# A change to a kernel

A Trainium2 kernel in raw Bass. Each change is traced through the code before it is run; then its result is given, and at the end why.

## The inputs

From the reference program:

~~~python
D_MODEL = 1024
BATCH = 1
SEQ = 512
DEPTH = 2
DEC_BATCH = 8
DEC_SEQ = 1
PAST_LEN = 2048
PAGE_SIZE = 128
N_MIXERS = 2
N_GMLP = (DEPTH + 1) // 2
N_ATT = DEPTH // 2
CHUNK = 128
GMLP_WIDTH = 2 * D_MODEL
GMLP_GROUPS = 8
GMLP_GROUP_DIM = GMLP_WIDTH // GMLP_GROUPS
N_HEADS = 16
HEAD_DIM = D_MODEL // N_HEADS
N_KV_HEADS = 4
GROUP = N_HEADS // N_KV_HEADS
IDX_HEADS = 8
IDX_DIM = 64
TOPK_MAX = 256
Q_BLOCK = 128
ROPE_THETA = 10000.0
IDX_SCALE = (IDX_DIM ** -0.5) * (IDX_HEADS ** -0.5)
ATT_SIZES = (N_HEADS * HEAD_DIM, N_KV_HEADS * HEAD_DIM, N_KV_HEADS * HEAD_DIM,
             IDX_HEADS * IDX_DIM, IDX_DIM, IDX_HEADS)
ATT_PROJ = sum(ATT_SIZES)
PEER_HEADS = 8
N_KEYS = 128
N_EXPERTS = N_KEYS * N_KEYS
PEER_TOPK = 16
PEER_KEY_DIM = 256
PEER_HALF = PEER_KEY_DIM // 2
PEER_BLOCK = 128
EPS = 1e-6
kernel_name = "gmlp_dsa_peer_hybrid_step"
~~~

The reference program's inputs, by name, type and shape:

~~~text
x_prompt: float32 [1, 512, 1024]
x_sample: float32 [8, 1, 1024]
cache_k: float32 [1, 160, 128, 4, 64]
cache_v: float32 [1, 160, 128, 4, 64]
cache_idx_k: float32 [1, 160, 128, 64]
page_table: int32 [8, 16]
norm_mix_g: float32 [2, 1024]
norm_ffn_g: float32 [2, 1024]
gmlp_w_in: float32 [1, 1024, 4096]
gmlp_v_g: float32 [1, 2048]
gmlp_w_s: float32 [1, 8, 128, 128]
gmlp_b_s: float32 [1, 8, 128]
gmlp_w_out: float32 [1, 2048, 1024]
att_w_in: float32 [1, 1024, 2120]
att_q_norm_g: float32 [1, 64]
att_k_norm_g: float32 [1, 64]
att_idx_k_norm_g: float32 [1, 64]
att_w_out: float32 [1, 1024, 1024]
peer_w_q: float32 [2, 1024, 2048]
peer_sub_k1: float32 [2, 128, 128]
peer_sub_k2: float32 [2, 128, 128]
peer_u: float32 [2, 16384, 1024]
peer_v: float32 [2, 16384, 1024]
~~~

## The kernel

This version passes the check below. Parts that the changes do not touch are left out, as marked.

~~~python
import math
from contextlib import ExitStack
import numpy as np
import concourse.bass as bass
from concourse import mybir
F32 = mybir.dt.float32
F32R = mybir.dt.float32r
BF16 = mybir.dt.bfloat16
U32 = mybir.dt.uint32
I32 = mybir.dt.int32
ALU = mybir.AluOpType
ACT = mybir.ActivationFunctionType
AX = mybir.AxisListType.X
P = 128
D = 1024
KC = D // P
TP, TS = 512, 8
T = TP + TS
HT = T // 2
# ... lines 20 to 25 left out
NHEAD, NKV, HD, IH = 16, 4, 64, 8
# ... lines 27 to 34 left out
LOW = -3.0e38
PHASES = [("v_in", VT), ("u_in", VT), ("w_out", VT), ("q0", HTN), ("s0", NK), ("y0", NK),
          ("att", 20), ("ao", 8), ("q1", HTN), ("s1", NK), ("y1", NK)]
BASE = {}
# ... lines 39 to 51 left out
        self.at = 0
    def up(self, by=1):
        self.at = self.at + by
        return by
# ... lines 56 to 60 left out
PAST, PAGES, NPOOL = 2048, 16, 160
SK = PAST + 1
UNIT = 4
NU = PAGES // UNIT
# ... lines 65 to 70 stand in the diff
    stop_slab = N_SLABS if layers == 2 else BASE["att"]
    es = ExitStack()
    with es:
        def sem(name):
            return es.enter_context(nc.semaphore(name))
        START = 16512
        def at(name, shape, dt, offset):
            assert offset + int(np.prod(shape[1:])) * mybir.dt.size(dt) <= 212800, (name, offset)
            return nc.alloc_sbuf_tensor_at(name, shape, dt, offset=START + offset)
        place = [0]
        def sb(name, shape, dt=F32):
# ... lines 82 to 85 left out
        h_at = place[0]
# ... lines 87 to 92 left out
        ident = sb("ident", [P, P])
# ... lines 94 to 99 left out
        rstd = sb("rstd", [P, T])
        top = place[0]
        def region(start=None):
            p = [top if start is None else start]
            def take(name, shape, dt=F32):
                t = at(name, shape, dt, p[0])
                p[0] += (int(np.prod(shape[1:])) * mybir.dt.size(dt) + 31) // 32 * 32
                take.end = p[0]
                return t
            take.end = p[0]
            return take
        take = region()
# ... lines 112 to 131 left out
        take = region()
# ... lines 133 to 154 left out
        HG = TG // 2
# ... lines 156 to 160 left out
        take = region()
# ... lines 162 to 165 left out
        end_y = take.end
        take = region()
        kiT = take("kiT", [P, T])
# ... lines 169 to 175 stand in the diff
        qA = take("qA", [P, 8, T])
        wi_tok = take("wi_tok", [P, 4, IH])
        mx = take("mx", [P, 64])
        nmx = take("nmx", [P, 64])
# ... lines 180 to 186 stand in the diff
        sinT = take("sinT", [P, T])
        rot = take("rot", [P, P])
# ... lines 189 to 195 stand in the diff
        after_tiles = take.end
        again_take = region(t_at)
        prob = [again_take(f"prob{r}", [P, 512]) for r in range(2)]
# ... lines 199 to 205 stand in the diff
        again = take("again", [P, 3])
# ... lines 207 to 226 stand in the diff
        gate_d = [nc.dram_tensor(f"gate_d{l}", [NG, P, NK, TG], F32).ap() for l in range(2)]
        raw_loaded = [sem(f"raw_loaded{r}") for r in range(4)]
        hi_done, lo_done, slab_done = sem("hi_done"), sem("lo_done"), sem("slab_done")
# ... lines 230 to 242 left out
        dve_step, act_step = sem("dve_step"), sem("act_step")
# ... lines 244 to 259 left out
        prep_done, prep_taken = sem("prep_done"), sem("prep_taken")
# ... lines 261 to 274 stand in the diff
        kv_out = sem("kv_out")
# ... lines 276 to 282 stand in the diff
                sp.dma_start(raw[r][:], a["slabs"][n].rearrange("p (c m) -> p c m", c=KC)).then_inc(
                    raw_loaded[r], 16)
            sp.dma_start(x[:], a["xT"]).then_inc(loaded, 16)
            for r in range(4):
                load(r, r)
            def next_load(q, r):
                sp.wait_ge(hi_done, q * 4 + (r - 3))
                sp.wait_ge(lo_done, q * 4 + (r - 3))
# ... lines 291 to 295 left out
            def peer_loads(l, last):
# ... lines 297 to 312 left out
                for b in range(4):
                    steps(12)
                    q1 = done[0] // 4
                    with sp.Fori(q1, q1 + P // HG // 4, 1) as q:
                        for r in range(4):
                            step(q, r)
                            if r % 2:
                                half = q * 4 + (b * P // HG - 4 * q1 + r + H0)
# ... lines 321 to 323 left out
                store_gates(NG - 1, 0, 2 * (H0 + TP // HG) + 4)
                steps(NK - done[0])
                loads(BASE[f"s{l}"] + NK + 4, last)
            def page(b, u, j):
                return sp.value_load(table[0:1, bass.ds(b * PAGES + u * UNIT + j, 1)], min_val=0, max_val=NPOOL - 1)
            loads(4, BASE["s0"] + 4)
            peer_loads(0, min(stop_slab, BASE["ao"] + 4))
# ... lines 331 to 354 stand in the diff
        @block.tensor
        def _(pe):
            def slab(n, r, par, m_hi, m_lo, start=True, stop=True, free=None):
# ... lines 358 to 361 left out
                for c in range(KC):
# ... lines 363 to 433 left out
            def peer(l):
# ... lines 435 to 484 left out
                base = BASE[f"y{l}"]
# ... lines 486 to 497 left out
            def attention():
                base = BASE["att"]
# ... lines 500 to 529 left out
                for b in range(4):
                    pe.transpose(misc[:, 2, b * IH:(b + 1) * IH], wiT[0:IH, b * P:(b + 1) * P], ident[0:IH, 0:IH])
                pe.matmul(misc[0:HD, 3, 0:TS], sel8[:], wiT[0:IH, TP:T], start=True, stop=True).then_inc(prep_done, 1)
                for j in range(2):
                    for b, (t0, w) in enumerate(BLOCK):
                        bank = misc[0:w, j, b * P:(b + 1) * P] if b < 4 else acc[0:w, 0, 0, j * P:(j + 1) * P]
# ... lines 536 to 588 stand in the diff
                    if i >= 2:
                        pe.wait_ge(log_taken, i - 1)
                    pe.matmul(acc[:, 0, i % 2, 0:(b + 1) * P], qA[p0:p0 + HD, h // 2, b * P:(b + 1) * P],
                              kT2[p0:p0 + HD, h // 4, 0:(b + 1) * P], start=True, stop=True).then_inc(log_done, 1)
                def turn(i):
                    b, h = divmod(i, NHEAD)
# ... lines 595 to 603 left out
                def pv(i):
# ... lines 605 to 608 left out
                    for k in range(b + 1):
                        last = pe.matmul(misc[:, i % 2, 0:HD], probT[i % 2][:, k, :],
                                         v_tok[:, k, (h // 4) * HD:(h // 4 + 1) * HD], start=k == 0, stop=k == b)
                    last.then_inc(pv_done, 1)
                for b in range(4):
                    for h in range(NHEAD + 2):
                        i = b * NHEAD + h
                        if h < NHEAD:
                            log_of(i)
                        if 1 <= h <= NHEAD:
# ... lines 619 to 624 stand in the diff
                        last = pe.transpose(acc[:, 1, k // 4, (k % 4) * P:(k % 4 + 1) * P], o_tok[:, k * P:(k + 1) * P],
# ... lines 626 to 665 stand in the diff
            peer(0)
# ... lines 667 to 674 left out
        def _(act):
# ... lines 676 to 760 left out
            def peer(l):
# ... lines 762 to 785 left out
                for b, (t0, w) in enumerate(BLOCK):
# ... lines 787 to 802 left out
                    if b < 4:
                        C0 = b * P // TG
                        q1 = done[0] // 4
                        with act.Fori(q1, q1 + P // HG // 4, 1) as q:
                            for r in range(4):
# ... lines 808 to 811 left out
                                half = q * 4 + (C0 * 2 - 4 * q1 + r + H0)
# ... lines 813 to 854 left out
            def attention():
                base = BASE["att"]
# ... lines 857 to 875 left out
                act.dma_start(outs["kiT"], kiT[0:HD]).then_inc(kv_out, 16)
                act.wait_ge(prep_done, 2)
                act.activation(v_tok[:, 0:4, :].rearrange("p b (j f) -> p j b f", j=2),
# ... lines 879 to 901 stand in the diff
                    act.wait_ge(nmx_done, i + 1)
                    act.activation(prob[i % 2][:, 0:n], prob[i % 2][:, 0:n], ACT.Exp, bias=nmx[:, i:i + 1],
                                   scale=HD ** -0.5, accum_out=psums[:, i:i + 1]).then_inc(exp_done, 1)
                def take_turned(i):
                    b = i // NHEAD
# ... lines 907 to 909 left out
                    act.activation(probT[i % 2][:, 0:b + 1, :], acc[:, 1, i % 2, 0:(b + 1) * P].rearrange(
                        "p (k t) -> p k t", t=P), ACT.Copy).then_inc(pT_done, 1)
                for b in range(4):
                    for h in range(NHEAD + 1):
                        i = b * NHEAD + h
                        if h < NHEAD:
# ... lines 916 to 918 left out
                    for k in range(2):
# ... lines 920 to 940 stand in the diff
                act.wait_ge(act_step, step.at)
                act.activation(h_hi[:, :, TP:T], oS[:], ACT.Copy).then_inc(oS_done, 1)
                plain("ao")
            peer(0)
# ... lines 945 to 951 stand in the diff
# ... lines 952 to 956 left out
        def _(dve):
# ... lines 958 to 1178 left out
            def attention():
                base = BASE["att"]
# ... lines 1181 to 1216 left out
                for s in range(20):
# ... lines 1218 to 1220 left out
                    src = acc[:, par, :, 0:HT]
# ... lines 1222 to 1233 left out
                    if kind not in ROPED:
                        dve.tensor_copy(halves(dest[kind](j)), src).then_inc(acc_free_dve, 1)
# ... lines 1236 to 1238 left out
                dve.wait_ge(rope_done, 20)
# ... lines 1240 to 1248 stand in the diff
                                    qA[odd * HD:(odd + 1) * HD, h // 2, TP:T]).then_inc(dve_step, step.up())
                for p in range(2):
                    for kk in range(2):
                        dve.tensor_copy(knew[kk * HD:(kk + 1) * HD, p, :],
                                        kT2[kk * HD:(kk + 1) * HD, 2 * p + kk, TP:T]).then_inc(dve_step, step.up())
                dve.wait_ge(dve_step, step.at)
                dve.sem_inc(qM_ready, 1)
# ... lines 1256 to 1265 stand in the diff
                    dve.wait_ge(relu_done, i + 1)
                    if h:
                        dve.wait_ge(idx_added, i)
                        dve.scalar_tensor_tensor(idxs[:, b, 0:n], relu[i % 2][:, 0:n], wi_tok[:, b, h:h + 1],
                                                 idxs[:, b, 0:n], ALU.mult, ALU.add).then_inc(idx_added, 1)
                    else:
                        dve.tensor_scalar(idxs[:, b, 0:n], relu[i % 2][:, 0:n], wi_tok[:, b, h:h + 1], None,
                                          ALU.mult).then_inc(idx_added, 1)
                dve.wait_ge(idx_added, 3 * IH)
# ... lines 1275 to 1278 left out
                for _ in range(KEEP_P // 8):
                    for b in range(1, 4):
                        dve.max(m8[:, b - 1, :], idxs[:, b, 0:(b + 1) * P]).then_inc(dve_step, step.up())
                    dve.wait_ge(dve_step, step.at)
                    for b in range(1, 4):
                        keys = idxs[:, b, 0:(b + 1) * P]
                        dve.match_replace(keys, m8[:, b - 1, :], keys, LOW).then_inc(dve_step, step.up())
                    dve.wait_ge(dve_step, step.at)
                for b in range(1, 4):
                    keys = idxs[:, b, 0:(b + 1) * P]
# ... lines 1289 to 1298 stand in the diff
                    dve.wait_ge(log_done, i + 1)
                    if i >= 2:
                        dve.wait_ge(ptr_done, i - 1)
                    dve.tensor_tensor_reduce(out=prob[i % 2][:, 0:n], in0=acc[:, 0, i % 2, 0:n], in1=idxs[:, b, 0:n],
                                             scale=1.0, scalar=LOW, op0=ALU.add, op1=ALU.max,
                                             accum_out=mx[:, i:i + 1]).then_inc(log_taken, 1)
                    dve.wait_ge(log_taken, i + 1)
                    dve.tensor_scalar(nmx[:, i:i + 1], mx[:, i:i + 1], -(HD ** -0.5), None, ALU.mult).then_inc(
# ... lines 1307 to 1315 left out
                for b in range(4):
# ... lines 1317 to 1324 left out
                    for k in range(2):
                        dve.wait_ge(oT_hi, 2 * b + k + 1)
                        part = h_hi[:, 4 * k:4 * k + 4, b * P:(b + 1) * P]
# ... lines 1328 to 1357 stand in the diff
                for m in range(8):
                    dve.wait_ge(slab_done, BASE["ao"] + m + 1)
                    dve.tensor_tensor(halves(x[:, m, :]), halves(x[:, m, :]), acc[:, m % 2, :, 0:HT], ALU.add).then_inc(
# ... lines 1361 to 1371 left out
        def _(pool):
# ... lines 1373 to 1389 left out
            def peer(l):
# ... lines 1391 to 1393 left out
                def gate_low(half, t0, par, first=False):
                    shape = [P, HG, P]
# ... lines 1396 to 1457 left out
def rotary():
    f = np.float32
    half = HD // 2
# ... lines 1461 to 1467 left out
def layout(i, layers=2):
# ... lines 1469 to 1481 left out
    keys = np.stack([np.asarray(i[n])[l].T for l in range(2) for n in ("peer_sub_k1", "peer_sub_k2")], 1)
    gains = np.stack([np.asarray(i[n])[l].reshape(KC, P).T for l in range(2) for n in ("norm_mix_g", "norm_ffn_g")], 1)
    s, t = np.arange(P)[:, None], np.arange(P)[None, :]
    arrays = {
# ... lines 1486 to 1492 left out
        "mbias": np.asarray(i["gmlp_b_s"])[0].reshape(-1),
        "wsT": ws.transpose(2, 0, 1),
        "wdiag": np.broadcast_to(ws[:, 0, 0][None, :, None], (TS, GROUPS, TS)),
        "wcaus": (s <= t).astype(f),
        "weye": np.eye(TS, dtype=f),
        "subk": keys,
    }
# ... lines 1500 to 1507 stand in the diff
            "again": g,
# ... lines 1509 to 1519 stand in the diff
    import concourse.bacc as bacc
# ... lines 1521 to 1523 left out
    a = {n: nc.dram_tensor(f"{n}_in", v.shape, mybir.dt.from_np(v.dtype), kind="ExternalInput").ap()
# ... lines 1525 to 1534 left out
~~~

## The check

Each version is built for the chip and then run in the instruction-level simulator with its race detector on. The run must end, and the outputs must be finite and agree with the reference within bounds. A version can fail by a data race, a semaphore race, a deadlock, NaN or inf, wrong values, a read of memory that it has not written, or a refusal by the build. The simulator fills memory that was never written with NaN and refuses most reads of bytes that still belong to an earlier tile.

## Change 1, to the kernel above

~~~diff
--- before.py
+++ after.py
@@ -65,6 +65,9 @@
 UK = UNIT * P
 IDX_SCALE = (HD ** -0.5) * (IH ** -0.5)
 KEEP_P, KEEP_S = 128, 256
+LANES = P // TS
+DIGITS = 32 // 4 + 3
+STEPS = NU * TS
 OUT = -1.0e30
 def build(nc, a, outs, layers=2):
     LAST_L = layers - 1
@@ -169,7 +172,6 @@
         wiT = take("wiT", [P, T])
         qi_at = take.end
         qiT = take("qiT", [P, 4, T])
-        score8 = at("score8", [TS, SK], F32, qi_at)
         kT2 = take("kT2", [P, NKV, T])
         vA = take("vA", [P, 2, T])
         v_tok = take("v_tok", [P, NB, 2 * P])
@@ -180,7 +182,7 @@
         psums = take("psums", [P, 64])
         rinv = take("rinv", [P, 64])
         m8 = take("m8", [P, 3, 8])
-        qiM = take("qiM", [HD, TS * (HD + 8)])
+        qiM = take("qiM", [P, TS * (HD + 8)])
         assert take.end >= sq_at + 4 * KC * T
         t_at = take.end
         cosT = take("cosT", [P, T])
@@ -189,7 +191,7 @@
         headones = take("headones", [P, P])
         traw = [take(f"traw{r}", [P, T]) for r in range(2)]
         sqh = [take(f"sqh{r}", [P, T]) for r in range(2)]
-        ra = take("ra", [P, T])
+        ra = rstd
         rb = take("rb", [P, T])
         ms_h = take("ms_h", [P, T])
         rms_h = take("rms_h", [P, T])
@@ -199,7 +201,7 @@
         probT = [again_take(f"probT{r}", [P, 4, P]) for r in range(2)]
         o_tok = again_take("o_tok", [P, D])
         pT_s = again_take("pT_s", [P, PAGES, P])
-        assert again_take.end <= after_tiles
+        take = region(max(after_tiles, again_take.end))
         relu = prob
         idxs = take("idxs", [P, 4, 512])
         cbias = take("cbias", [P, P])
@@ -207,20 +209,35 @@
         sel8 = take("sel8", [8, HD])
         e64 = take("e64", [HD, TS])
         e8 = take("e8", [P, TS])
-        e8T = take("e8T", [TS, P])
-        wiB = take("wiB", [HD, TS])
+        lanes = take("lanes", [P, 11], U32)
+        lane_step = take("lane_step", [P, 3])
+        lane_sum = take("lane_sum", [P, P])
+        digit = take("digit", [P, 1], U32)
+        bits = take("bits", [P, 1], U32)
+        trial = take("trial", [P, 1], U32)
+        flip = take("flip", [P, 1], U32)
+        limit = take("limit", [P, 1], U32)
+        hit = take("hit", [P, 1])
+        count = take("count", [P, 1])
+        need = take("need", [P, 1])
+        cutoff = take("cutoff", [P, 2])
         knew = take("knew", [P, 2, TS])
         pnew = take("pnew", [P, TS])
         pnewT = take("pnewT", [TS, P])
         oS = take("oS", [P, 8, TS])
         smx = take("smx", [P, 4])
         table = take("table", [1, TS * PAGES], I32)
-        unit = [take(f"unit{r}", [P, 2, UK]) for r in range(4)]
+        unit = [take(f"unit{r}", [P, UNIT, 2 * P + HD]) for r in range(4)]
         qM = take("qM", [P, 2, TS * (P + 16)])
-        logits_at = take.end
         logits = take("logits", [P, SK])
-        relu_s = at("relu_s", [HD, SK], F32, logits_at)
-        end_a = take.end
+        h_take = region(h_at)
+        relu_s = h_take("relu_s", [HD, SK])
+        score = h_take("score", [P, SK])
+        behind = h_take("behind", [P, SK])
+        wiB = h_take("wiB", [HD, TS, LANES])
+        passed = h_take("passed", [P, SK], BF16)
+        tied = at("tied", [P, SK], F32, h_at)
+        assert h_take.end <= h_at + 2 * 4 * KC * T
         acc = es.enter_context(nc.psum_tensor("acc", [P, 2, 2, 512], F32))
         misc = es.enter_context(nc.psum_tensor("misc", [P, 4, 512], F32))
         act_d = [nc.dram_tensor(f"act_d{l}", [NK, P, T], F32).ap() for l in range(2)]
@@ -261,14 +278,14 @@
         idx_done, relu_done, idx_added = sem("idx_done"), sem("relu_done"), sem("idx_added")
         unit_loaded = [sem(f"unit_loaded{r}") for r in range(4)]
         unit_used = sem("unit_used")
-        s_idx_done, s_relu_done = sem("s_idx_done"), sem("s_relu_done")
+        s_new_done, s_relu_done = sem("s_new_done"), sem("s_relu_done")
         s_score_done, s_score_taken = sem("s_score_done"), sem("s_score_taken")
-        s_log_done, s_log_taken = sem("s_log_done"), sem("s_log_taken")
+        s_log_taken = sem("s_log_taken")
         log_done, log_taken, nmx_done = sem("log_done"), sem("log_taken"), sem("nmx_done")
         exp_done, ptr_done, pT_done, pv_done = sem("exp_done"), sem("ptr_done"), sem("pT_done"), sem("pv_done")
         o_done, oT_done, oT_hi, oT_lo = sem("o_done"), sem("oT_done"), sem("oT_hi"), sem("oT_lo")
-        mask_ready, bias_done, bias_taken = sem("mask_ready"), sem("bias_done"), sem("bias_taken")
-        s_top = sem("s_top")
+        hit_ready, behind_loaded = sem("hit_ready"), sem("behind_loaded")
+        digit_done = sem("digit_done")
         s_max_done, s_exp_done, s_prob_done = sem("s_max_done"), sem("s_exp_done"), sem("s_prob_done")
         s_ptr_done, s_pT_done = sem("s_ptr_done"), sem("s_pT_done")
         s_pv_done, oS_done = sem("s_pv_done"), sem("oS_done")
@@ -276,7 +293,7 @@
         vout = sem("vout")
         block = es.enter_context(nc.Block())
         N_CONST = 11
-        N_ATT = 11
+        N_ATT = 13
         @block.sync
         def _(sp):
             def load(n, r):
@@ -331,24 +348,16 @@
             if layers == 2:
                 sp.wait_ge(att_loaded, 16 * N_ATT)
                 with sp.Fori(0, NU, 1) as u:
-                    for b in range(TS):
-                        r = b % 4
+                    for b in range(0, TS, 2):
                         sp.wait_ge(unit_used, u * TS + (b + 1))
                         for j in range(UNIT):
-                            sp.dma_start(unit[r][0:HD, 0, j * P:(j + 1) * P],
-                                         a["cikT"][bass.ds(page(b, u, j), 1)].squeeze(0)).then_inc(unit_loaded[r], 16)
-                with sp.Fori(0, NU, 1) as u:
-                    for b in range(TS):
-                        r = b % 4
-                        sp.wait_ge(unit_used, u * TS + (NU * TS + b + 1))
-                        for j in range(UNIT):
-                            sp.dma_start(unit[r][:, :, j * P:(j + 1) * P],
-                                         a["ckT"][bass.ds(page(b, u, j), 1)].squeeze(0)).then_inc(unit_loaded[r], 16)
+                            sp.dma_start(unit[b % 4][:, j, :], a["ck"][bass.ds(page(b, u, j), 1)].squeeze(0)).then_inc(
+                                unit_loaded[b % 4], 16)
                 with sp.Fori(0, TS, 1) as b:
                     for u in range(NU):
-                        sp.wait_ge(unit_used, b * NU + (2 * NU * TS + u + 1))
+                        sp.wait_ge(unit_used, b * NU + (STEPS + u + 1))
                         for j in range(UNIT):
-                            sp.dma_start(unit[u][:].rearrange("p a (b f) -> p (a b) f", f=2 * P)[:, j, :],
+                            sp.dma_start(unit[u][:, j, 0:2 * P],
                                          a["cv"][bass.ds(page(b, u, j), 1)].squeeze(0)).then_inc(unit_loaded[u], 16)
                 loads(BASE["ao"] + 4, BASE["s1"] + 4)
                 peer_loads(1, N_SLABS)
@@ -536,53 +545,84 @@
                         last = pe.transpose(bank, vA[:, j, t0:t0 + w], ident[:])
                 last.then_inc(prep_done, 1)
                 pe.wait_ge(prep_taken, 2)
-                for i in range(3 * IH):
+                def index_of(i):
                     b, h = 1 + i // IH, i % IH
                     p0 = (h % 2) * HD
                     if i >= 2:
                         pe.wait_ge(relu_done, i - 1)
-                    pe.matmul(misc[:, 2 + i % 2, 0:(b + 1) * P], qiT[p0:p0 + HD, h // 2, b * P:(b + 1) * P],
+                    pe.matmul(acc[:, 0, i % 2, 0:(b + 1) * P], qiT[p0:p0 + HD, h // 2, b * P:(b + 1) * P],
                               kiT[p0:p0 + HD, 0:(b + 1) * P], start=True, stop=True).then_inc(idx_done, 1)
-                pe.wait_ge(relu_done, 3 * IH)
                 pe.wait_ge(qM_ready, 1)
-                for u in range(NU):
-                    if u >= 2:
-                        pe.wait_ge(s_relu_done, u - 1)
-                    for b in range(TS):
-                        r = b % 4
-                        pe.wait_ge(unit_loaded[r], 16 * UNIT * (2 * u + b // 4 + 1))
-                        last = pe.matmul(misc[0:HD, 2 + u % 2, :], qiM[:, b * HD:(b + 1) * HD], unit[r][0:HD, 0, :],
-                                         start=b == 0, stop=b == TS - 1)
-                        last.then_inc(unit_used, 1)
-                pe.wait_ge(s_relu_done, NU - 1)
-                for b in range(TS):
-                    last = pe.matmul(misc[0:HD, 2, 0:1], qiM[:, b * HD:(b + 1) * HD], kiT[0:HD, TP + b:TP + b + 1],
-                                     start=b == 0, stop=b == TS - 1)
-                last.then_inc(s_idx_done, 1)
-                for u in range(NU + 1):
-                    n = UK if u < NU else 1
-                    pe.wait_ge(s_relu_done, NU + 1)
-                    if u >= 2:
-                        pe.wait_ge(s_score_taken, u - 1)
-                    pe.matmul(misc[0:TS, 2 + u % 2, 0:n], wiB[:], relu_s[:, u * UK:u * UK + n], start=True,
-                              stop=True).then_inc(s_score_done, 1)
-                pe.wait_ge(s_score_taken, NU + 1)
-                for u in range(NU):
-                    if u >= 2:
+                for k in range(STEPS):
+                    u, b = divmod(k, TS)
+                    r = b % 4
+                    if k < IH:
+                        for i in range(3):
+                            index_of(3 * k + i)
+                    if b == 0 and u >= 2:
+                        pe.wait_ge(s_relu_done, 2 * (u - 1))
                         pe.wait_ge(s_log_taken, u - 1)
-                    for b in range(TS):
-                        r = b % 4
-                        pe.wait_ge(unit_loaded[r], 16 * UNIT * (2 * (NU + u) + b // 4 + 1))
-                        for p in range(2):
-                            last = pe.matmul(misc[:, 2 + u % 2, :], qM[:, p, b * P:(b + 1) * P], unit[r][:, p, :],
-                                             start=b == 0 and p == 0, stop=b == TS - 1 and p == 1)
-                        last.then_inc(unit_used, 1)
+                    pe.wait_ge(unit_loaded[r], 16 * UNIT * (2 * u + b // 4 + 1))
+                    for half in range(2):
+                        rows = slice(half * HD, (half + 1) * HD)
+                        pe.matmul((acc[0:HD, 1, u % 2, 0:UK // 2] if half == 0 else misc[0:HD, u % 2, 0:UK // 2]
+                                   ).rearrange("p (j x) -> p j x", j=UNIT),
+                                  qiM[rows, b * HD:(b + 1) * HD], unit[r][rows, :, 2 * P:2 * P + HD],
+                                  start=b == 0, stop=b == TS - 1)
+                    for p in range(2):
+                        last = pe.matmul(misc[:, 2 + u % 2, :].rearrange("p (j x) -> p j x", j=UNIT),
+                                         qM[:, p, b * P:(b + 1) * P], unit[r][:, :, p * P:(p + 1) * P],
+                                         start=b == 0 and p == 0, stop=b == TS - 1 and p == 1)
+                    last.then_inc(unit_used, 1)
+                pe.wait_ge(s_relu_done, 2 * (NU - 1))
                 pe.wait_ge(s_log_taken, NU - 1)
                 for b in range(TS):
+                    pe.matmul(acc[0:HD, 1, 0, 0:1], qiM[0:HD, b * HD:(b + 1) * HD], kiT[0:HD, TP + b:TP + b + 1],
+                              start=b == 0, stop=b == TS - 1)
                     for p in range(2):
                         last = pe.matmul(misc[:, 2, 0:1], qM[:, p, b * P:(b + 1) * P], knew[:, p, b:b + 1],
                                          start=b == 0 and p == 0, stop=b == TS - 1 and p == 1)
-                last.then_inc(s_log_done, 1)
+                last.then_inc(s_new_done, 1)
+                for u in range(NU + 1):
+                    n = UK if u < NU else 1
+                    pe.wait_ge(s_relu_done, 2 * NU + 1)
+                    if u >= 2:
+                        pe.wait_ge(s_score_taken, u - 1)
+                    pe.matmul(misc[:, u % 2, 0:n], wiB[:].rearrange("p b j -> p (b j)"),
+                              relu_s[:, u * UK:u * UK + n], start=True, stop=True).then_inc(s_score_done, 1)
+                pe.wait_ge(s_score_taken, NU + 1)
+                for k in range(DIGITS):
+                    pe.wait_ge(hit_ready, k + 1)
+                    pe.matmul(misc[:, 0, 0:1], lane_sum[:], hit[:], start=True, stop=True).then_inc(digit_done, 1)
+                pe.wait_ge(relu_done, 3 * IH)
+                pe.wait_ge(s_prob_done, 2)
+                for k in range(NU):
+                    if k >= 2:
+                        pe.wait_ge(s_pT_done, k - 1)
+                    for j in range(UNIT):
+                        g = k * UNIT + j
+                        last = pe.transpose(misc[:, 2 + k % 2, j * P:(j + 1) * P], logits[:, g * P:(g + 1) * P], ident[:])
+                    last.then_inc(s_ptr_done, 1)
+                pe.wait_ge(s_pT_done, NU - 1)
+                pe.transpose(misc[0:TS, 2, 0:P], pnew[:], ident[:]).then_inc(s_ptr_done, 1)
+                def s_values(k):
+                    b, u = divmod(k, NU)
+                    if k == 0:
+                        pe.wait_ge(s_pT_done, NU + 1)
+                    pe.wait_ge(unit_loaded[u], 16 * UNIT * (2 * NU + b + 1))
+                    for j in range(UNIT):
+                        for p in range(2):
+                            c0 = b * 16 + p * 8
+                            last = pe.matmul(misc[:, 2 + p, b * 8:b * 8 + 8], unit[u][:, j, p * P:(p + 1) * P],
+                                             pT_s[:, u * UNIT + j, c0:c0 + 8], start=u == 0 and j == 0, stop=False)
+                    last.then_inc(unit_used, 1)
+                    if u == NU - 1:
+                        for p in range(2):
+                            c0 = b * 16 + p * 8
+                            last = pe.matmul(misc[:, 2 + p, b * 8:b * 8 + 8], v_tok[0:TS, 4, p * P:(p + 1) * P],
+                                             pnewT[:, c0:c0 + 8], start=False, stop=True)
+                        if b == TS - 1:
+                            last.then_inc(s_pv_done, 1)
                 def log_of(i):
                     b, h = divmod(i, NHEAD)
                     p0 = (h % 2) * HD
@@ -619,6 +659,8 @@
                             turn(i - 1)
                         if h >= 2:
                             pv(i - 2)
+                        if h % 2 and h < NHEAD:
+                            s_values(i // 2)
                     pe.wait_ge(o_done, NHEAD * (b + 1))
                     pe.wait_ge(pT_done, NHEAD * (b + 1))
                     for k in range(8):
@@ -626,40 +668,6 @@
                                             ident[:])
                         if k % 4 == 3:
                             last.then_inc(oT_done, 1)
-                pe.wait_ge(mask_ready, 1)
-                for u in range(NU + 1):
-                    n = UK if u < NU else 1
-                    if u >= 2:
-                        pe.wait_ge(bias_taken, u - 1)
-                    pe.matmul(misc[:, 2 + u % 2, 0:n], e8T[:], score8[:, u * UK:u * UK + n], start=True,
-                              stop=True).then_inc(bias_done, 1)
-                pe.wait_ge(s_prob_done, 2)
-                for k in range(NU):
-                    if k >= 2:
-                        pe.wait_ge(s_pT_done, k - 1)
-                    for j in range(UNIT):
-                        g = k * UNIT + j
-                        last = pe.transpose(misc[:, 2 + k % 2, j * P:(j + 1) * P], logits[:, g * P:(g + 1) * P], ident[:])
-                    last.then_inc(s_ptr_done, 1)
-                pe.wait_ge(s_pT_done, NU - 1)
-                pe.transpose(misc[0:TS, 2, 0:P], pnew[:], ident[:]).then_inc(s_ptr_done, 1)
-                pe.wait_ge(s_pT_done, NU + 1)
-                pe.wait_ge(oT_lo, 8)
-                for b in range(TS):
-                    for u in range(NU):
-                        pe.wait_ge(unit_loaded[u], 16 * UNIT * (4 * NU + b + 1))
-                        vals = unit[u][:].rearrange("p a (b f) -> p (a b) f", f=2 * P)
-                        for j in range(UNIT):
-                            for p in range(2):
-                                c0 = b * 16 + p * 8
-                                last = pe.matmul(misc[:, p, b * 8:b * 8 + 8], vals[:, j, p * P:(p + 1) * P],
-                                                 pT_s[:, u * UNIT + j, c0:c0 + 8], start=u == 0 and j == 0, stop=False)
-                        last.then_inc(unit_used, 1)
-                    for p in range(2):
-                        c0 = b * 16 + p * 8
-                        last = pe.matmul(misc[:, p, b * 8:b * 8 + 8], v_tok[0:TS, 4, p * P:(p + 1) * P],
-                                         pnewT[:, c0:c0 + 8], start=False, stop=True)
-                last.then_inc(s_pv_done, 1)
                 pe.wait_ge(oS_done, 2)
             norm(1)
             linear("q0")
@@ -879,23 +887,59 @@
                                misc[:, 0:2, :].rearrange("p j (b f) -> p j b f", b=4), ACT.Copy).then_inc(act_step,
                                                                                                           step.up())
                 act.activation(v_tok[0:TS, 4, :], acc[0:TS, 0, 0, 0:2 * P], ACT.Copy).then_inc(prep_taken, 1)
-                for i in range(3 * IH):
-                    n = (2 + i // IH) * P
-                    act.wait_ge(idx_done, i + 1)
-                    if i >= 2:
-                        act.wait_ge(idx_added, i - 1)
-                    act.activation(relu[i % 2][:, 0:n], misc[:, 2 + i % 2, 0:n], ACT.Relu).then_inc(relu_done, 1)
+                def page(b, u, j):
+                    return act.value_load(table[0:1, b * PAGES + u * UNIT + j:b * PAGES + u * UNIT + j + 1], min_val=0,
+                                          max_val=NPOOL - 1)
+                def load_unit(k):
+                    u, b = divmod(k, TS)
+                    act.wait_ge(unit_used, k + 1)
+                    for j in range(UNIT):
+                        act.dma_start(unit[b % 4][:, j, :], a["ck"][bass.ds(page(b, u, j), 1)].squeeze(0)).then_inc(
+                            unit_loaded[b % 4], 16)
+                def take_products(u, n):
+                    if u < NU:
+                        keys = relu_s[:, u * UK:u * UK + n].rearrange("p (j h x) -> p j h x", j=UNIT, h=2)
+                        act.activation(keys[:, :, 0], acc[0:HD, 1, u % 2, 0:UK // 2].rearrange(
+                            "p (j x) -> p j x", j=UNIT), ACT.Relu).then_inc(s_relu_done, 1)
+                        act.activation(keys[:, :, 1], misc[0:HD, u % 2, 0:UK // 2].rearrange(
+                            "p (j x) -> p j x", j=UNIT), ACT.Relu).then_inc(s_relu_done, 1)
+                    else:
+                        act.activation(relu_s[:, PAST:SK], acc[0:HD, 1, 0, 0:n], ACT.Relu).then_inc(s_relu_done, 1)
+                    act.activation(logits[:, u * UK:u * UK + n], misc[:, 2 + (u % 2), 0:n], ACT.Copy).then_inc(
+                        s_log_taken, 1)
+                act.wait_ge(slab_done, base + 20)
+                act.dma_start(behind[:], a["behind"].partition_broadcast(P)).then_inc(behind_loaded, 16)
+                load_unit(1)
+                load_unit(3)
+                for k in range(STEPS):
+                    if k < IH:
+                        for i in range(3 * k, 3 * k + 3):
+                            n = (2 + i // IH) * P
+                            act.wait_ge(idx_done, i + 1)
+                            if i >= 2:
+                                act.wait_ge(idx_added, i - 1)
+                            act.activation(relu[i % 2][:, 0:n], acc[:, 0, i % 2, 0:n], ACT.Relu).then_inc(relu_done, 1)
+                    if k % TS == TS - 1:
+                        act.wait_ge(unit_used, 4 + k + 1)
+                        take_products(k // TS, UK)
+                    if k % 2 and k + 4 < STEPS:
+                        load_unit(k + 4)
+                act.wait_ge(s_new_done, 1)
+                take_products(NU, 1)
                 for u in range(NU + 1):
                     n = UK if u < NU else 1
-                    act.wait_ge(unit_used, 4 + TS * (u + 1)) if u < NU else act.wait_ge(s_idx_done, 1)
-                    act.activation(relu_s[:, u * UK:u * UK + n], misc[0:HD, 2 + (u % 2), 0:n], ACT.Relu).then_inc(
-                        s_relu_done, 1)
-                act.wait_ge(s_score_done, NU + 1)
-                for u in range(NU + 1):
-                    n = UK if u < NU else 1
-                    act.wait_ge(unit_used, 4 + TS * (NU + u + 1)) if u < NU else act.wait_ge(s_log_done, 1)
-                    act.activation(logits[:, u * UK:u * UK + n], misc[:, 2 + (u % 2), 0:n], ACT.Copy).then_inc(
-                        s_log_taken, 1)
+                    act.wait_ge(s_score_done, u + 1)
+                    act.activation(score[:, u * UK:u * UK + n], misc[:, u % 2, 0:n], ACT.Copy).then_inc(s_score_taken, 1)
+                act.wait_ge(s_max_done, 1)
+                act.activation(logits[:], logits[:], ACT.Exp, bias=smx[:, 1:2], scale=HD ** -0.5,
+                               accum_out=smx[:, 2:3]).then_inc(s_exp_done, 1)
+                for k in range(NU + 1):
+                    act.wait_ge(s_ptr_done, k + 1)
+                    if k < NU:
+                        act.activation(pT_s[:, 4 * k:4 * k + 4, :], misc[:, 2 + k % 2, :].rearrange(
+                            "p (k t) -> p k t", t=P), ACT.Copy).then_inc(s_pT_done, 1)
+                    else:
+                        act.activation(pnewT[:], misc[0:TS, 2, 0:P], ACT.Copy).then_inc(s_pT_done, 1)
                 def exp_of(i):
                     b = i // NHEAD
                     n = (b + 1) * P
@@ -920,21 +964,11 @@
                         act.wait_ge(oT_done, 2 * b + k + 1)
                         act.activation(h_hi[:, 4 * k:4 * k + 4, b * P:(b + 1) * P],
                                        acc[:, 1, k, :].rearrange("p (k t) -> p k t", t=P), ACT.Copy).then_inc(oT_hi, 1)
-                act.wait_ge(s_max_done, 1)
-                act.activation(logits[:], logits[:], ACT.Exp, bias=smx[:, 1:2], scale=HD ** -0.5,
-                               accum_out=smx[:, 2:3]).then_inc(s_exp_done, 1)
-                for k in range(NU + 1):
-                    act.wait_ge(s_ptr_done, k + 1)
-                    if k < NU:
-                        act.activation(pT_s[:, 4 * k:4 * k + 4, :], misc[:, 2 + k % 2, :].rearrange(
-                            "p (k t) -> p k t", t=P), ACT.Copy).then_inc(s_pT_done, 1)
-                    else:
-                        act.activation(pnewT[:], misc[0:TS, 2, 0:P], ACT.Copy).then_inc(s_pT_done, 1)
                 act.wait_ge(s_pv_done, 1)
                 for p in range(2):
                     for kk in range(2):
                         for odd in range(2):
-                            src = misc[kk * HD:(kk + 1) * HD, p, 0:HD].rearrange("d (b j) -> d j b", j=8)
+                            src = misc[kk * HD:(kk + 1) * HD, 2 + p, 0:HD].rearrange("d (b j) -> d j b", j=8)
                             last = act.activation(oS[odd * HD:(odd + 1) * HD, 4 * p + 2 * kk:4 * p + 2 * kk + 2, :],
                                                   src[:, 4 * kk + odd:4 * kk + odd + 3:2, :], ACT.Copy)
                             last.then_inc(act_step, step.up())
@@ -945,7 +979,8 @@
             if layers == 2:
                 act.wait_ge(acc_free_dve, DVE_TILES["att"] + 2)
                 for dst, src in ((cosT, "cos"), (sinT, "sin"), (rot, "rot"), (headones, "headones"), (again, "again"),
-                                 (cbias, "cbias"), (sel8, "sel8"), (e64, "e64"), (e8, "e8"), (e8T, "e8T"),
+                                 (cbias, "cbias"), (sel8, "sel8"), (e64, "e64"), (e8, "e8"), (lanes, "lanes"),
+                                 (lane_step, "lane_step"), (lane_sum, "lane_sum"),
                                  (table, "table")):
                     act.dma_start(dst[:], a[src]).then_inc(att_loaded, 16)
                 norm(2, lambda c: (acc_free_dve, DVE_TILES["att"] - 8 + c + 3))
@@ -1240,9 +1275,11 @@
                 def diag(t, width):
                     return t.rearrange("p (b w) -> p b w", w=width)
                 qi_rows = diag(qiM[:], HD + 8)
-                for odd in range(2):
-                    dve.tensor_copy(qi_rows[:, :, odd:8:2], qiT[odd * HD:(odd + 1) * HD, :, TP:T].rearrange(
-                        "d i b -> d b i")).then_inc(dve_step, step.up())
+                for half in range(2):
+                    for odd in range(2):
+                        dve.tensor_copy(qi_rows[half * HD:(half + 1) * HD, :, odd:8:2],
+                                        qiT[odd * HD:(odd + 1) * HD, :, TP:T].rearrange("d i b -> d b i")).then_inc(
+                            dve_step, step.up())
                 for h in range(NHEAD):
                     p, kk, odd = h // 8, h // 4 % 2, h % 2
                     dve.tensor_copy(diag(qM[:, p, :], P + 16)[kk * HD:(kk + 1) * HD, :, h],
@@ -1256,10 +1293,54 @@
                 dve.wait_ge(prep_done, 1)
                 dve.tensor_scalar(wi_tok[:].rearrange("p b h -> p (b h)"), misc[:, 2, 0:4 * IH], IDX_SCALE, None,
                                   ALU.mult).then_inc(dve_step, step.up())
-                dve.scalar_tensor_tensor(wiB[:], misc[0:HD, 3, 0:TS], IDX_SCALE, e64[:], ALU.mult, ALU.mult).then_inc(
+                shape = [HD, TS, LANES]
+                dve.scalar_tensor_tensor(wiB[:], misc[0:HD, 3, 0:TS].unsqueeze(2).to_broadcast(shape), IDX_SCALE,
+                                         e64[:].unsqueeze(2).to_broadcast(shape), ALU.mult, ALU.mult).then_inc(
                     dve_step, step.up())
                 dve.wait_ge(dve_step, step.at)
                 dve.sem_inc(prep_taken, 1)
+                def ordered(op):
+                    op.then_inc(dve_step, step.up())
+                    dve.wait_ge(dve_step, step.at)
+                def trials(values, at_least, wanted, k):
+                    ordered(dve.tensor_scalar(passed[:], values, at_least, 0.0, ALU.is_ge, ALU.add,
+                                              accum_out=count[:]))
+                    dve.tensor_scalar(hit[:], count[:], wanted, None, ALU.is_ge).then_inc(hit_ready, 1)
+                    dve.wait_ge(digit_done, k + 1)
+                def search():
+                    dve.memset(bits[:], 0).then_inc(dve_step, step.up())
+                    dve.memset(cutoff[:, 1:2], 0.0).then_inc(dve_step, step.up())
+                    dve.wait_ge(dve_step, step.at)
+                    dve.wait_ge(s_score_taken, NU + 1)
+                    for k in range(8):
+                        ordered(dve.tensor_tensor(trial[:], bits[:], lanes[:, k:k + 1], ALU.bitwise_or))
+                        ordered(dve.tensor_tensor(limit[:], trial[:], lanes[:, 8:9] if k == 0 else flip[:],
+                                                  ALU.bitwise_xor))
+                        trials(score[:], limit[:].bitcast(F32), float(KEEP_S), k)
+                        ordered(dve.tensor_copy(digit[:], misc[:, 0, 0:1]))
+                        ordered(dve.tensor_scalar(digit[:], digit[:], 28 - 4 * k, None, ALU.logical_shift_left))
+                        ordered(dve.tensor_tensor(bits[:], bits[:], digit[:], ALU.bitwise_or))
+                        if k == 0:
+                            ordered(dve.tensor_scalar(flip[:].bitcast(I32), bits[:].bitcast(I32), 31, None,
+                                                      ALU.arith_shift_right))
+                            ordered(dve.tensor_tensor(flip[:], flip[:], lanes[:, 10:11], ALU.bitwise_xor))
+                            ordered(dve.tensor_tensor(flip[:], flip[:], lanes[:, 9:10], ALU.bitwise_or))
+                    ordered(dve.tensor_tensor(cutoff[:, 0:1].bitcast(U32), bits[:], flip[:], ALU.bitwise_xor))
+                    dve.wait_ge(behind_loaded, 16)
+                    dve.scalar_tensor_tensor(tied[:], score[:], cutoff[:, 0:1], behind[:], ALU.is_equal,
+                                             ALU.mult).then_inc(dve_step, step.up())
+                    dve.wait_ge(dve_step, step.at)
+                    ordered(dve.tensor_scalar(score[:], score[:], cutoff[:, 0:1], 0.0, ALU.is_gt, ALU.add,
+                                              accum_out=count[:]))
+                    ordered(dve.tensor_scalar(need[:], count[:], -1.0, float(KEEP_S), ALU.mult, ALU.add))
+                    for k in range(3):
+                        ordered(dve.tensor_tensor(limit[:].bitcast(F32), cutoff[:, 1:2], lane_step[:, k:k + 1],
+                                                  ALU.add))
+                        trials(tied[:], limit[:].bitcast(F32), need[:], 8 + k)
+                        ordered(dve.scalar_tensor_tensor(cutoff[:, 1:2], misc[:, 0, 0:1], float(LANES ** (2 - k)),
+                                                         cutoff[:, 1:2], ALU.mult, ALU.add))
+                    ordered(dve.scalar_tensor_tensor(score[:], tied[:], cutoff[:, 1:2], score[:], ALU.is_ge, ALU.add))
+                    ordered(dve.tensor_scalar(score[:], score[:], 0.0, OUT, ALU.is_equal, ALU.mult))
                 for i in range(3 * IH):
                     b, h = 1 + i // IH, i % IH
                     n = (b + 1) * P
@@ -1289,10 +1370,19 @@
                     dve.tensor_scalar(keys, keys, LOW, OUT, ALU.not_equal, ALU.mult).then_inc(dve_step, step.up())
                 dve.tensor_copy(idxs[:, 0, 0:P], cbias[:]).then_inc(dve_step, step.up())
                 dve.wait_ge(dve_step, step.at)
-                for u in range(NU + 1):
-                    n = UK if u < NU else 1
-                    dve.wait_ge(s_score_done, u + 1)
-                    dve.tensor_copy(score8[:, u * UK:u * UK + n], misc[0:TS, 2 + u % 2, 0:n]).then_inc(s_score_taken, 1)
+                search()
+                dve.wait_ge(s_log_taken, NU + 1)
+                dve.tensor_tensor_reduce(out=logits[:], in0=logits[:], in1=score[:], scale=1.0, scalar=LOW,
+                                         op0=ALU.add, op1=ALU.max, accum_out=smx[:, 0:1]).then_inc(
+                    dve_step, step.up())
+                dve.wait_ge(dve_step, step.at)
+                dve.tensor_scalar(smx[:, 1:2], smx[:, 0:1], -(HD ** -0.5), None, ALU.mult).then_inc(s_max_done, 1)
+                dve.wait_ge(s_exp_done, 1)
+                dve.reciprocal(smx[:, 3:4], smx[:, 2:3]).then_inc(dve_step, step.up())
+                dve.wait_ge(dve_step, step.at)
+                dve.tensor_scalar(logits[:], logits[:], smx[:, 3:4], None, ALU.mult).then_inc(s_prob_done, 1)
+                dve.wait_ge(s_prob_done, 1)
+                dve.tensor_scalar(pnew[:], e8[:], logits[:, PAST:SK], None, ALU.mult).then_inc(s_prob_done, 1)
                 def biased(i):
                     b = i // NHEAD
                     n = (b + 1) * P
@@ -1328,30 +1418,6 @@
                         dve.tensor_tensor(h_lo[:, 4 * k:4 * k + 4, b * P:(b + 1) * P],
                                           acc[:, 1, k, :].rearrange("p (k t) -> p k t", t=P), part.bitcast(F32),
                                           ALU.subtract).then_inc(oT_lo, 1)
-                dve.wait_ge(s_score_taken, NU + 1)
-                for k in range(KEEP_S // 8):
-                    dve.max(m8[0:TS, 0, :], score8[:]).then_inc(s_top, 1)
-                    dve.wait_ge(s_top, k * 2 + 1)
-                    dve.match_replace(score8[:], m8[0:TS, 0, :], score8[:], LOW).then_inc(s_top, 1)
-                    dve.wait_ge(s_top, k * 2 + 2)
-                dve.tensor_scalar(score8[:], score8[:], LOW, OUT, ALU.not_equal, ALU.mult).then_inc(mask_ready, 1)
-                for u in range(NU + 1):
-                    n = UK if u < NU else 1
-                    dve.wait_ge(bias_done, u + 1)
-                    part = logits[:, u * UK:u * UK + n]
-                    if u == 0:
-                        dve.wait_ge(s_log_taken, NU + 1)
-                    dve.tensor_tensor(part, part, misc[:, 2 + u % 2, 0:n], ALU.add).then_inc(bias_taken, 1)
-                dve.wait_ge(bias_taken, NU + 1)
-                dve.tensor_reduce(smx[:, 0:1], logits[:], AX, ALU.max).then_inc(dve_step, step.up())
-                dve.wait_ge(dve_step, step.at)
-                dve.tensor_scalar(smx[:, 1:2], smx[:, 0:1], -(HD ** -0.5), None, ALU.mult).then_inc(s_max_done, 1)
-                dve.wait_ge(s_exp_done, 1)
-                dve.reciprocal(smx[:, 3:4], smx[:, 2:3]).then_inc(dve_step, step.up())
-                dve.wait_ge(dve_step, step.at)
-                dve.tensor_scalar(logits[:], logits[:], smx[:, 3:4], None, ALU.mult).then_inc(s_prob_done, 1)
-                dve.wait_ge(s_prob_done, 1)
-                dve.tensor_scalar(pnew[:], e8[:], logits[:, PAST:SK], None, ALU.mult).then_inc(s_prob_done, 1)
                 dve.wait_ge(oS_done, 1)
                 dve.tensor_tensor(h_lo[:, :, TP:T], oS[:], h_hi[:, :, TP:T].bitcast(F32), ALU.subtract).then_inc(
                     oS_done, 1)
@@ -1500,8 +1566,16 @@
     if layers == 2:
         cos, sin, swap = rotary()
         g = np.stack([np.tile(np.asarray(i[n])[0], 2) for n in ("att_q_norm_g", "att_k_norm_g", "att_idx_k_norm_g")], 1)
-        ck = np.asarray(i["cache_k"])[0]
-        own = np.arange(P)[:, None] // 16 == np.arange(TS)[None, :]
+        ck, cik = np.asarray(i["cache_k"])[0], np.asarray(i["cache_idx_k"])[0]
+        own = np.arange(P)[:, None] // LANES == np.arange(TS)[None, :]
+        lane, lane_sample = np.arange(P) % LANES, np.arange(P) // LANES
+        u32 = np.uint32
+        top, every = u32(1 << 31), u32(0xFFFFFFFF)
+        digits = lane[:, None].astype(u32) << (28 - 4 * np.arange(8, dtype=u32))[None, :]
+        digits[:, 0] = np.maximum(digits[:, 0], 1 << 28)
+        lanes = np.concatenate([digits,
+                                np.where(lane < LANES // 2, every, top)[:, None],
+                                np.full((P, 1), top), np.full((P, 1), every)], 1).astype(u32)
         arrays |= {
             "cos": cos, "sin": sin, "rot": swap,
             "headones": np.kron(np.eye(2, dtype=f), np.ones((HD, HD), f)),
@@ -1509,11 +1583,13 @@
             "cbias": np.where(t <= s, f(0), f(OUT)).astype(f),
             "sel8": np.tile(np.eye(IH, dtype=f), (1, TS)),
             "e64": np.kron(np.eye(TS, dtype=f), np.ones((IH, 1), f)),
-            "e8": own.astype(f), "e8T": own.T.astype(f),
+            "e8": own.astype(f), "lanes": lanes, "behind": np.arange(SK, 0, -1).astype(f),
+            "lane_step": (lane[:, None] * LANES ** np.arange(2, -1, -1)).astype(f),
+            "lane_sum": (own[:, lane_sample] & (lane > 0)[:, None]).astype(f),
             "table": np.asarray(i["page_table"]).reshape(1, -1),
-            "ckT": ck.reshape(NPOOL, P, 2, P).transpose(0, 3, 2, 1),
+            "ck": np.concatenate([ck.reshape(NPOOL, P, 2, P).transpose(0, 3, 2, 1).reshape(NPOOL, P, 2 * P),
+                                  cik.reshape(NPOOL, 2, HD, HD).transpose(0, 1, 3, 2).reshape(NPOOL, P, HD)], 2),
             "cv": np.asarray(i["cache_v"])[0].reshape(NPOOL, P, NKV * HD),
-            "cikT": np.asarray(i["cache_idx_k"])[0].transpose(0, 2, 1),
         }
     return {k: np.ascontiguousarray(v) for k, v in arrays.items()}
 def kernel(**inputs):
~~~

### Trace

1. Hunks in order.
- Constants: `LANES`=16, `DIGITS`=11, `STEPS`=32.
- SBUF: `score8` and `e8T` go. `qiM` grows to 128 partitions, and `ra` aliases `rstd`. `unit` becomes [P,4,320]. `relu_s`, `score`, `behind`, `wiB`, `passed` and `tied` sit at `h_at`.
- Semaphores: new `s_new_done`, `hit_ready`, `behind_loaded`, `digit_done`. `N_ATT`=13.
- SP: merged `ck` loads for even b. The `cv` loads wait on `STEPS + u + 1`.
- PE: `index_of` moves to `acc[:,0]`. One unit loop writes `acc[0:HD,1]`, `misc` 0/1 and `misc` 2/3. Score and digit matmuls follow, and `s_values` is interleaved with the prompt loop on `misc` 2/3.
- ACT: loads for odd b, `take_products`, score copies, sample softmax moved earlier, `oS` read from `2 + p`.
- DVE: `qi_rows` in two halves, broadcast `wiB`, `search()`.
- Host: `lanes`, `lane_step`, `lane_sum`, `behind`, `ck`.

2. Constant loads and space. The list holds 9+1+2+1 = 13 DMAs, matching `N_ATT`. The h region takes 3×8224 + 512 + 4128 = 29312 bytes, under 2·4·8·520 = 33280. The main region total cannot be formed from the printed lines.

3. Key loads. The old waits use `unit_used` ≥ k+1 for load k and `4 + TS*(u+1)` for a finished u, so four credits precede the loop; the line that posts them is left out.
- Load k needs step k−4 done, the last reader of slot k%4.
- SP takes k=0,2,…,30, slots 0 and 2. ACT takes 1, 3, then k+4 for odd k, giving 5…31, slots 1 and 3.
- PE waits for 64·(2u+b//4+1): k=0 needs 64, k=5 needs 128, k=31 needs 512.
- In ACT iteration 1, `load_unit(5)` needs step 1 done. Step 1 needs `relu_done` ≥ 4 (i=5), which ACT gives earlier in that iteration. No cycle forms.
- First `cv` load: wait 33 means step 28 done, the last reader of slot 0. Slot 3 waits 36, step 31. PE waits 64·(8+b+1) = 576 for b=0. The counts agree.

4. Can DVE starve the index chain? ACT relu i waits for `idx_added` ≥ i−1, and DVE runs its 24 additions straight after `prep_taken`. `search()` comes later, after the top-k rounds, so the chain completes.

5. PSUM in the unit loop. Half 0 (rows 0–63) writes `acc[0:HD,1,u%2]` and half 1 (rows 64–127) writes `misc[0:HD,u%2]`, so the two row tiles use different banks. Banks are reused at u≥2 behind `s_relu_done` ≥ 2(u−1) and `s_log_taken` ≥ u−1. At u=0, `misc` 0–3 were read by DVE and ACT before their `prep_taken` increments, which PE awaits at 2. `index_of(0)` overwrites `acc[:,0,0]` behind the same wait. The new-key matmuls wait for 6 and 3, which cover u=2 on `acc[.,1,0]` and `misc` 2. Score matmuls wait for `s_relu_done` ≥ 9 = 8+1, after the last relu reads of `misc` 0/1.

6. Key order. `cik.reshape(NPOOL,2,HD,HD).transpose(0,1,3,2)` gives partition = half·64+d and column = key within the half. The relu view "p (j h x)" puts it at j·128+h·64+x, the same order as `logits`. The memset of `qiM` is left out.

7. Overlays on h. `behind` is loaded after `slab_done` ≥ base+20, the last att slab. `wiB` follows `prep_done` ≥ 1. `tied` overwrites `relu_s` after `s_score_taken` ≥ 5, which follows the last score matmul. `h_hi` is rewritten behind `oT_done`, which follows `s_prob_done` ≥ 2 on PE and so the last read of `score`. The uses of `ra` and `rstd` are left out.

8. Prompt-loop overlays. `pT_s` lies in `again_take`, apart from `prob`, `probT` and `o_tok`, and `take` now starts beyond it. It is written after `s_prob_done`. `relu = prob` was last read by DVE before `idx_added` ≥ 24, ahead of `biased`.

9. Search handshake. DVE writes `hit` (`hit_ready` k+1), PE multiplies into `misc[:,0,0:1]`, and DVE waits for `digit_done` k+1. It reads that column in an `ordered` op before the next `hit`. There are 8+3 = 11 rounds, equal to `DIGITS`. `hit` has one SBUF and no PSUM input, and the `cutoff` update has one PSUM input. The Trainium skill, "VectorE: DVE Perf Modes", warns that a scalar written by the previous DVE op reads stale without a semaphore. `limit`, `count`, `need` and `cutoff` each pass through `ordered`.

10. Search values. At k=0 the smallest trial is 1<<28, giving limit 0xEFFFFFFF, a finite float. Lane 15 gives 0x70000000. Later trials keep the top nibble in 1…14, so no NaN limit arises. `lane_sum` adds the hits of lanes 1–15 of the sample. A negative cutoff above −2 has nibble ≥ 4, so the digit is right. The tie rounds take `need` earliest ties through `behind`, with range 16³ = 4096 > 2049. `score` ends as 0 for kept keys and `OUT` otherwise. Operand types of the bitwise ops are uniform, and the printed lines give no ground for a refusal.

11. Transposes. `misc` 2/3 were last read by ACT under `s_log_taken` 5, which DVE awaits before `s_prob_done`. `s_values(0)` waits for `s_pT_done` ≥ 5. `log_of(0)` follows `relu_done` ≥ 24. `turn(0)` on `acc[:,1,0]` follows `s_relu_done` ≥ 9.

12. `s_values` coverage. Odd h<16 gives i//2 = 8·b + 0…7, so k=0…31 in order, with b,u = divmod(k,4). The last increments `s_pv_done`, awaited by ACT after the prompt loop.

13. Do interleaved groups disturb the sample accumulation? The Trainium skill, "PSUM — Partial Sum Buffer", states that a first matmul clears the written bits over its whole bank on the quadrants it writes, so two open groups that both start in one bank and quadrant conflict.
- The old code used `misc[:, p]`, banks 0/1, after the prompt loop. `pv` writes `misc[:, i % 2, 0:HD]`, banks 0/1.
- The new code uses `2 + p`, banks 2/3. `log_of` writes `acc[:,0]`; `take_turned` and the `oT` transposes use `acc[:,1]`.
- No printed line starts a group in banks 2/3 between u=0 and u=3 of one b.
- Group b+1 starts only after b's `stop=True`, and it clears bits without touching data.
- ACT reads banks 2/3 only after `s_pv_done`. DVE's evacuation of `pv` is left out.

14. ACT neighbours. `take_products(NU,1)` reads `misc[:, 2+0]` and `acc[.,1,0]`, as PE wrote them. The two `s_relu_done` increments come from one queue that the PSUM page calls strict FIFO. The sample `Exp` follows `s_max_done`, which follows `s_log_taken` ≥ 5. The score copies precede it, so DVE's search is not blocked. ACT first reads `table` in `load_unit(1)`. Its order after `att_loaded` rests on ACT lines that are left out, and the `prep_done` chain needs `sel8` from the same load set.

15. Removed waits. `oT_lo` ≥ 8 stood before the old writes to banks 0/1 and has no role for banks 2/3. `s_score_done` before the `logits` copy went with the `relu_s` overlay on `logits`, which no longer exists.

16. Weighing. No printed line shows a fault that is certain or possible. The remaining exposure is in unseen parts: SBUF total, the `ra = rstd` alias, the size of the `qiM` memset, and registers for ACT's unrolled `value_load`s. The riskiest new access is `tied` written over `relu_s`, closed by `dve.wait_ge(s_score_taken, NU + 1)`. The forecast is a pass.

Verdict before the run: it passes the check (chance of passing: 62 in 100).

### Result

The version passed the check.

## Why change 1 passed

A near version produced NaN or inf:

~~~text
NonfiniteError: limit_170 has 8 nan elements, 6.25%
~~~

From that version to this one:

~~~diff
--- before.py
+++ after.py
@@ -1572,5 +1572,7 @@
         u32 = np.uint32
         top, every = u32(1 << 31), u32(0xFFFFFFFF)
-        lanes = np.concatenate([lane[:, None].astype(u32) << (28 - 4 * np.arange(8, dtype=u32))[None, :],
+        digits = lane[:, None].astype(u32) << (28 - 4 * np.arange(8, dtype=u32))[None, :]
+        digits[:, 0] = np.maximum(digits[:, 0], 1 << 28)
+        lanes = np.concatenate([digits,
                                 np.where(lane < LANES // 2, every, top)[:, None],
                                 np.full((P, 1), top), np.full((P, 1), every)], 1).astype(u32)
~~~

The weak point is round k=0 of `search()`. `bits` is 0, so `trial` equals `lanes[:, 0:1]`. `limit` is `trial` xor `lanes[:, 8:9]`, which is `every` (0xFFFFFFFF) for lanes 0–7. `trials` then reads `limit[:].bitcast(F32)`.

Without the clamp, lane 0 has `trial` 0 and `limit` 0xFFFFFFFF, a NaN pattern. `lane` is 0 on one partition per sample, 8 of 128, or 6.25%. That matches "limit_170 has 8 nan elements, 6.25%". The message names the tile, not the round, but round 0 comes first, and its NaN follows from `bits` being set to 0 and the constants in `lanes`, whatever the scores are.

`digits[:, 0] = np.maximum(digits[:, 0], 1 << 28)` gives lane 0 the trial of lane 1, so `limit` is 0xEFFFFFFF, which is finite. Lanes 7, 8 and 15 give 0x8FFFFFFF, 0 and 0x70000000. The digit does not change, because `lane_sum` is masked by `lane > 0` and lane 0's `hit` is multiplied by zero.

The deciding rule comes from the message: a NaN that a DVE op reads as F32 from an intermediate tile fails the run even when that lane is later discarded. The unclamped version on a chip is not run. Later rounds stay finite when the first digit lies in 1…14, which depends on the scores.

The trace in hindsight. The forecast was right.

Step 10 decided it: "the smallest trial is 1<<28, giving limit 0xEFFFFFFF". It did not name lane 0 or the clamp. Its range "1…14" rests on score magnitudes, not on a line. Step 16 ranked `tied` as the riskiest access; the near run failed on `limit` instead.

Steps 2, 3, 6, 7, 13 and 14 rested on left-out lines: the SBUF total, the four `unit_used` credits, the `qiM` memset, `ra = rstd`, the `pv` evacuation and ACT's order after `att_loaded`. The pass settles these, and the `value_load` registers, for the build and simulator only.

To carry over. When a search builds float thresholds by or/xor on integer bits and bitcasts them to F32, work out the pattern for the extreme lanes of the first round, including lanes whose result is masked out later. An all-ones pattern that a DVE op reads as F32 is NaN and fails the check at that read.
